# A change to a kernel

A Trainium2 kernel in raw Bass. Each change is traced through the code before it is run; then its result is given, and at the end why.

## The inputs

From the reference program:

~~~python
D_MODEL = 1024
BATCH = 1
SEQ = 512
DEPTH = 1
PLE_DIM = 256
GRID_W = 64
ATTN_HEAD_DIM = 64
ATTN_HEADS = (D_MODEL // 2) // ATTN_HEAD_DIM
ATTN_KV_HEADS = ATTN_HEADS // 4
RET_HEAD_DIM = 128
RET_HEADS = (D_MODEL // 2) // RET_HEAD_DIM
ATTN_Q_W = ATTN_HEADS * ATTN_HEAD_DIM
ATTN_KV_W = ATTN_KV_HEADS * ATTN_HEAD_DIM
RET_W = RET_HEADS * RET_HEAD_DIM
IN_SPLITS = (ATTN_Q_W, ATTN_KV_W, ATTN_KV_W, RET_W, RET_W, RET_W, RET_W, D_MODEL, D_MODEL)
IN_W = ATTN_Q_W + 2 * ATTN_KV_W + 4 * RET_W + 2 * D_MODEL
D_FF = 4 * D_MODEL
Q_BLOCK = 128
RET_CHUNK = 128
ROPE_THETA = 10000.0
NORM_EPS = 1e-6
GN_EPS = 1e-5
kernel_name = "hybrid_gqa_retention_gated_encoder"
_drawn_inputs = setup_inputs
def setup_inputs(seed: int = 0) -> dict:
    key = jax.random.key(seed)
    ks = jax.random.split(key, 20)
    f32 = jnp.float32
    def w(k, shape, fan_in):
        return jax.random.normal(k, shape, f32) * (fan_in ** -0.5)
    def gain(k, shape):
        return 1.0 + 0.05 * jax.random.normal(k, shape, f32)
    gamma0 = 1.0 - 2.0 ** (-5.0 - jnp.arange(RET_HEADS, dtype=f32))
    logit0 = jnp.log(gamma0) - jnp.log1p(-gamma0)
    decay_logit = logit0[None, None, :] + 0.05 * jax.random.normal(ks[5], (DEPTH, 2, RET_HEADS), f32)
    return {
        "x": jax.random.normal(ks[0], (BATCH, SEQ, D_MODEL), f32),
        "p": jax.random.normal(ks[1], (DEPTH, BATCH, SEQ, PLE_DIM), f32),
        "mix_norm": gain(ks[2], (DEPTH, D_MODEL)),
        "w_in": w(ks[3], (DEPTH, D_MODEL, IN_W), D_MODEL),
        "attn_q_norm": gain(ks[4], (DEPTH, ATTN_HEAD_DIM)),
        "attn_k_norm": gain(ks[6], (DEPTH, ATTN_HEAD_DIM)),
        "ret_decay_logit": decay_logit,
        "ret_norm_gain": gain(ks[7], (DEPTH, RET_W)),
        "w_attn_o": w(ks[8], (DEPTH, ATTN_Q_W, D_MODEL), ATTN_Q_W),
        "w_ret_o": w(ks[9], (DEPTH, RET_W, D_MODEL), RET_W),
        "w_out": w(ks[10], (DEPTH, D_MODEL, D_MODEL), D_MODEL),
        "mlp_norm": gain(ks[11], (DEPTH, D_MODEL)),
        "w_up": w(ks[12], (DEPTH, D_MODEL, D_FF), D_MODEL),
        "w_down": w(ks[13], (DEPTH, D_FF, D_MODEL), D_FF),
        "ple_norm": gain(ks[14], (DEPTH, D_MODEL)),
        "w_ple_gate": w(ks[15], (DEPTH, D_MODEL, D_MODEL), D_MODEL),
        "w_ple": w(ks[16], (DEPTH, PLE_DIM, D_MODEL), PLE_DIM),
        "final_norm": gain(ks[17], (D_MODEL,)),
    }
def setup_inputs(seed=0):
    import zlib
    import numpy as np
    out = dict(_drawn_inputs(seed))
    spreads = {}
    factors = {'attn_q_norm': 8.0, 'attn_k_norm': 8.0, 'ret_norm_gain': 3.557, 'ple_norm': 27.29}
    for name, (base, spread) in spreads.items():
        noise = np.random.default_rng([zlib.crc32(name.encode()), seed]).standard_normal(out[name].shape)
        drawn = base * np.exp(spread * noise) if base else spread * noise
        out[name] = __import__('jax').numpy.asarray(drawn.astype(out[name].dtype))
    for name, factor in factors.items():
        out[name] = (out[name] * factor).astype(out[name].dtype)
    return out
~~~

## The kernel

This version passes the check below. Parts that the changes do not touch are left out, as marked.

~~~python
from contextlib import ExitStack, contextmanager
import concourse.bass as bass
from concourse import mybir
ALU = mybir.AluOpType
ACT = mybir.ActivationFunctionType
AX = mybir.AxisListType
F32 = mybir.dt.float32
F32R = mybir.dt.float32r
I32 = mybir.dt.int32
P = 128
D = 1024
SEQ = 512
PLE = 256
FF = 4 * D
C = 512
NT = SEQ // P
KD = D // P
HD = 64
NH = 8
KV = 2
RHD = 128
RH = 4
NORM_EPS = 1e-6
GN_EPS = 1e-5
# ... lines 25 to 33 stand in the diff
S_RO = S_AO + 4
S_OUT = S_RO + 4
S_UP0 = S_OUT + 8
S_MLP = S_UP0 + 4
# ... lines 38 to 44 left out
T_CR = T_SA + NT * HD // 2
T_SR = T_CR + NT * RHD // 2
T_END = T_SR + NT * RHD // 2
DELTA = SEQ + (NT - 1) * P
class Mark:
    def __init__(self, sem):
        self.sem, self.base, self.local = sem, 0, 0
    @property
    def value(self):
        return self.base + self.local
    def up(self):
        self.local += 1
        return self.value
@contextmanager
def counted(engine, count, marks):
    start = {m: m.value for m in marks}
    with engine.Fori(0, count) as i:
        for m, per in marks.items():
            m.base, m.local = i * per + start[m], 0
        yield i
        for m, per in marks.items():
            assert m.local == per, (m.sem, m.local, per)
    for m, per in marks.items():
        m.base, m.local = start[m] + count * per, 0
def build(nc, slabs, x_in, p_in, tables, delta_in, norms, q_gain, k_gain, ret_gain, fin_gain,
          decay, ple_spill, out):
    ctx = ExitStack()
    with ctx:
        sem = lambda name: ctx.enter_context(nc.semaphore(name))
        sb = lambda n, w, dt=F32: ctx.enter_context(nc.sbuf_tensor(n, [P, w], dt))
        ops = sb("ops", 24576, F32R)
        fp = sb("fp", 4096 + 8192 + 8192 + 2048 + 2048 + 896)
# ... lines 77 to 82 stand in the diff
            return t[:, a:a + n]
        w_hi = region(ops, 0, 4096).rearrange("p (s n) -> p s n", s=RING)
        w_lo = region(ops, 4096, 4096).rearrange("p (s n) -> p s n", s=RING)
        R1, R2 = 8192, 16384
        r1_hi = region(ops, R1, 4096).rearrange("p (k n) -> p k n", n=C)
# ... lines 88 to 95 stand in the diff
        prt_hi = region(ops, R2 + 4096, 2048).rearrange("p (k n) -> p k n", n=C)
        prt_lo = region(ops, R2 + 6144, 2048).rearrange("p (k n) -> p k n", n=C)
        rq_t = region(ops, R2, 1024).rearrange("p (s n) -> p s n", s=2)
        rk_t = region(ops, R2 + 1024, 1024).rearrange("p (s n) -> p s n", s=2)
        rv_st = region(ops, R2 + 2048, 1024).rearrange("p (t n) -> p t n", t=NT)
        at_hi, at_lo = prt_hi, prt_lo
        ry_hi = region(ops, R2, 2048).rearrange("p (k n) -> p k n", n=C)
        ry_lo = region(ops, R2 + 2048, 2048).rearrange("p (k n) -> p k n", n=C)
        f32 = lambda ap: ap.bitcast(F32)
        raw = region(fp, 0, 4096).rearrange("p (s n) -> p s n", s=RING)
        RR, GG = 4096, 12288
        ret = region(fp, RR, 8192).rearrange("p (c t n) -> p c t n", c=4, t=NT)
# ... lines 108 to 110 left out
        xs = region(fp, RR + 4096, 4096).rearrange("p (t n) -> p t n", t=NT)
        ple_r = region(fp, RR, 4096).rearrange("p (t n) -> p t n", t=NT)
        gate = region(fp, GG, 8192).rearrange("p (m n) -> p m n", n=C)
        q_raw = region(fp, GG, 2048).rearrange("p (t n) -> p t n", t=NT)
# ... lines 115 to 120 stand in the diff
        stage = region(fp, GG, 2048).rearrange("p (m n) -> p m n", n=C)
        fin_g = region(fp, GG + 2048, 1024)
        squares2 = region(fp, GG + 3072, 1024)
        out_sb = region(fp, GG + 4096, 4096).rearrange("p (t n) -> p t n", t=NT)
        sig = region(fp, GG + 4096, 4096).rearrange("p (c t n) -> p c t n", c=2, t=NT)
        PP = GG + 8192
        prob = region(fp, PP, 2048).rearrange("p (t n) -> p t n", t=NT)
        sc_f = region(fp, PP, 1024).rearrange("p (b n) -> p b n", b=2)
        r_rot = region(fp, PP, 1024).rearrange("p (c t n) -> p c t n", c=2, t=NT)
        delta = region(fp, PP + 1024, DELTA)
        ot = region(fp, PP + 2048, 2048).rearrange("p (k n) -> p k n", n=C)
        mask = region(fp, PP + 4096, DELTA)
# ... lines 133 to 135 left out
        cos_r = tab[:, T_CR:T_SR].rearrange("p (t d) -> p t d", t=NT)
        sin_r = tab[:, T_SR:T_END].rearrange("p (t d) -> p t d", t=NT)
        mix_g, mlp_g, ple_g = gains[:, 0:8], gains[:, 8:16], gains[:, 16:24]
        qg = gains[:, 24:88]
        kg = gains[:, 88:152]
# ... lines 141 to 145 left out
        hss = small[:, 12:20]
        hr = small[:, 20:28]
# ... lines 148 to 152 left out
        lg = small[:, 60:68]
# ... lines 154 to 157 left out
        otmp = rope_tmp[:, :]
# ... lines 159 to 163 left out
        s_drain = [sem(f"bank{b}_drained") for b in range(8)]
        s_ahi = sem("operand_hi_made")
# ... lines 166 to 176 left out
        s_rope = sem("roped")
        s_shift = sem("row_max_ready")
        s_prob = sem("probs_ready")
        s_otmp = sem("lo_half_copied")
        s_vst = sem("v_split")
        s_sct = sem("scores_split")
        s_mexp = sem("mask_exponent")
        s_mask = sem("mask_ready")
# ... lines 185 to 188 left out
        s_gs = sem("gate_sigmoid")
# ... lines 190 to 199 left out
        s_act = sem("act_steps")
        LOW = [0, 1, 2, 3]
        HIGH = [4, 5, 6, 7]
# ... lines 203 to 224 left out
        def _(pe):
# ... lines 226 to 241 left out
            def tile(s, j, kk, banks, x_hi, x_lo, k, k_end, tokens, n=C):
                used = slab_start(s) if kk == 0 else False
                cols = slice(kk * n, (kk + 1) * n)
                first, last = k == 0, k == k_end - 1
                for m, b in enumerate(banks):
                    if first:
                        begin(b)
                    wc = slice(kk * n + m * P, kk * n + (m + 1) * P)
                    xc = slice(m * P, (m + 1) * P)
                    done = b if last else None
                    if tokens:
                        three(ps[b][:, 0:n], x_hi[:, k, xc], x_lo[:, k, xc], w_hi[:, j, cols], w_lo[:, j, cols],
                              first, last, used and m == 0, done)
                    else:
                        three(ps[b][:, :], w_hi[:, j, wc], w_lo[:, j, wc], x_hi[:, k, :], x_lo[:, k, :],
                              first, last, used and m == 0, done)
            def slab(s, j, banks, x_hi, x_lo, k0, k_end, tokens, n=C):
                for kk in range(SLAB // n):
                    tile(s, j, kk, banks, x_hi, x_lo, k0 + kk, k_end, tokens, n)
            def turn(b, src):
                begin(b)
                for n in range(4):
                    m = pe.transpose(ps[b][:, n * P:(n + 1) * P], src(n), ident)
                m.then_inc(s_fill[b], 1)
# ... lines 266 to 270 left out
            turn_x(p_sb, 0, [4, 5])
            for b in (4, 5):
                pe.wait_ge(s_drain[b], fill[b].value)
            slab(S_PLE0, 0, LOW, pt_hi, pt_lo, 0, 2, True)
# ... lines 275 to 289 stand in the diff
                    b = HIGH[qt]
                    begin(b)
                    lhs = q_st[:, e, qt * P:(qt + 1) * P]
                    pe.matmul(ps[b][:, :], lhs, k_st[:, g, 0, :], start=True, stop=False)
                    pe.matmul(ps[b][:, :], lhs, k_st[:, g, 1, :], start=False, stop=True).then_inc(s_fill[b], 1)
            def turn_probs():
                for kt in range(NT):
                    b = HIGH[kt]
                    begin(b)
                    for qt in range(NT):
                        if kt == 0:
                            pe.wait_ge(s_prob, prob_m.up())
# ... lines 302 to 314 left out
            def attention(s0, pair, g):
                def half(n):
                    j = n // 2
                    tile(s0 + j, j, n % 2, LOW, r1_hi, r1_lo, n, KD, True)
                pe.wait_ge(s_rope, rope_m.up())
# ... lines 320 to 329 left out
                half(4)
                scores(1, g)
                half(5)
                half(6)
# ... lines 334 to 340 stand in the diff
                with counted(pe, 2, at_marks) as i:
                    attention(S_RET + 8 * g + i * 4, 2 * g + i, g)
            vst_m, sct_m = Mark(s_vst), Mark(s_sct)
            rr_m = Mark(s_rope)
            rr_m.local = rope_m.value
            re_marks = {fill[0]: 1, fill[1]: 1, fill[2]: 1, fill[3]: 1, fill[4]: 2, fill[5]: 2, fill[6]: 2,
                        fill[7]: 2, vst_m: 1, sct_m: 4, rr_m: 2}
            with counted(pe, RH, re_marks) as u:
                s0 = S_GATE + u * 4
                def half(n):
# ... lines 351 to 354 left out
                for b, c in ((4, 0), (5, 1)):
                    pe.wait_ge(s_rope, rr_m.up())
# ... lines 357 to 368 left out
                pe.wait_ge(s_vst, vst_m.up())
                for b in (6, 7):
                    begin(b)
                    for e in range(2):
                        it = 2 * (b - 6) + e
                        for jt in range(NT):
                            if it == 0:
                                pe.wait_ge(s_sct, sct_m.up())
# ... lines 377 to 382 left out
                half(7)
            def project(s, banks, x_hi, x_lo, k_end, tokens, ready=None):
                for j in range(k_end // 2):
                    if ready:
# ... lines 387 to 399 stand in the diff
                for j in range(k_end // 2):
                    if j == k_end // 2 - 1:
                        for b in HIGH:
                            pe.wait_ge(s_drain[b], fill[b].value)
                        turn_x(xs, 0, HIGH)
                    slab(s + j, (s + j) % RING, LOW, x_hi, x_lo, 2 * j, k_end, True)
            def chunk_from_turns(s, tokens):
                for j in range(4):
                    for n in (2 * j, 2 * j + 1):
                        if n == 2:
                            for b in LOW:
                                pe.wait_ge(s_drain[b], fill[b].value)
                            turn_x(xs, 4, LOW)
                        if n == 0:
                            for b in HIGH:
                                pe.wait_ge(s_drain[b], fill[b].value)
                        if n >= 4:
                            pe.wait_ge(s_drain[LOW[n - 4]], fill[LOW[n - 4]].value)
# ... lines 418 to 421 left out
            def down(s, slot, banks, first):
                for j in range(2):
                    if first:
                        for _ in range(2):
                            hid_m.up()
                        pe.wait_ge(s_hids, hid_m.value)
# ... lines 428 to 444 left out
        def _(act):
            fill = [Mark(s_fill[b]) for b in range(8)]
            ahi = Mark(s_ahi)
            steps = Mark(s_act)
            def ahead(s, slot):
                s3, n = s + 3, (slot + 3) % RING
                turn_of = s3 // RING + 1 if isinstance(s3, int) else None
                act.wait_ge(s_slab[n], 16 * turn_of)
                if not (isinstance(s, int) and s < 1):
                    act.wait_ge(s_used, s)
                act.activation(w_hi[:, n, :], raw[:, n, :], ACT.Copy).then_inc(s_hi, 1)
# ... lines 456 to 461 left out
            def filled(b):
                act.wait_ge(s_fill[b], fill[b].up())
            def skip(b):
                fill[b].up()
            def hi(dst, src, scale=1.0):
                ahi.up()
                return act.activation(dst, src, ACT.Copy, scale=scale).then_inc(s_ahi, 1)
            def drained(b, ins):
                ins.then_inc(s_drain[b], 1)
            act.dma_start(tab[:, :], tables).then_inc(s_tab, 16)
            act.dma_start(gains[:, 0:24], norms).then_inc(s_tab, 16)
            act.dma_start(qg, q_gain.partition_broadcast(P)).then_inc(s_tab, 16)
            act.dma_start(kg, k_gain.partition_broadcast(P)).then_inc(s_tab, 16)
# ... lines 475 to 481 left out
            for t in range(NT):
# ... lines 483 to 485 left out
                act.activation(squares, x0[:, t, :], ACT.Square, accum_out=ss[:, t:t + 1]).then_inc(s_ss, 1)
            act.wait_ge(s_dexp, 1)
            act.activation(lt[:, 1, :], lt[:, 0, :], ACT.Exp).then_inc(s_du, 1)
# ... lines 489 to 492 left out
            for t in range(NT):
                filled(t)
                if t % 2 == 0:
                    drained(t, act.copy(ple_w[:, t, 0:C], ps[t][:, :]))
            act.wait_ge(s_tab, 16 * 6)
# ... lines 498 to 531 stand in the diff
                    b = HIGH[qt]
                    filled(b)
                    act.wait_ge(s_shift, shift_m.up())
                    drained(b, act.activation(prob[:, qt, :], ps[b][:, :], ACT.Exp, bias=nb[:, qt:qt + 1],
                                              scale=HD ** -0.5, accum_out=den[:, qt:qt + 1]))
            def split_probs():
                for kt in range(NT):
                    filled(HIGH[kt])
# ... lines 540 to 546 stand in the diff
                    if t % 2 == 0:
                        drained(t, act.copy(ret[:, bass.ds(c, 1), t, :].rearrange("p a n -> p (a n)"), ps[t][:, :]))
            at_marks = {fill[0]: 1, fill[1]: 1, fill[2]: 1, fill[3]: 1, fill[4]: 5, fill[5]: 4, fill[6]: 4,
                        fill[7]: 6, ahi: 10, shift_m: 8}
# ... lines 551 to 568 left out
            act.dma_start(delta, delta_in).then_inc(s_dlt, 16)
            mexp_m = Mark(s_mexp)
            re_marks = {fill[0]: 1, fill[1]: 1, fill[2]: 1, fill[3]: 1, fill[4]: 2, fill[5]: 2, fill[6]: 2,
                        fill[7]: 2, ahi: 7, mexp_m: 1}
            with counted(act, RH, re_marks) as u:
# ... lines 574 to 580 stand in the diff
                    hi(dst[:, 0, :], ps[b][:, :])
                ahead_in(S_GATE, u, 4, 2, 2)
                for jt, b in enumerate((6, 7, 4, 5)):
                    skip(b)
                    act.wait_ge(s_drain[b], fill[b].value)
                    hi(prt_hi[:, jt, :], sc_f[:, jt % 2, :])
                ahead_in(S_GATE, u, 4, 3, 3)
                for b in (6, 7):
                    filled(b)
                    act.copy(otmp[:, (b - 6) * 256:(b - 5) * 256].rearrange("p (e n) -> p e n", e=2),
                             ps[b][:, :].rearrange("p (e s n) -> p e s n", e=2, s=2)[:, :, 1, :]).then_inc(s_otmp, 1)
                for m in LOW:
                    filled(m)
                    drained(m, act.copy(gate[:, bass.ds(u * 4 + m, 1), :].rearrange("p a n -> p (a n)"),
# ... lines 595 to 597 left out
            for t in range(NT):
                act.activation(ret[:, 1, t, :], ret[:, 3, t, :], ACT.Sigmoid).then_inc(s_rgs, 1)
            for b in LOW:
                act.wait_ge(s_drain[b], fill[b].value)
            for j in range(2):
# ... lines 603 to 622 stand in the diff
                    skip(HIGH[m] if j == 1 else LOW[m - 4])
                    act.wait_ge(s_mg, m + 1)
                    hi(r1_hi[:, m, :], merged[:, m, :])
            for b in HIGH:
# ... lines 627 to 630 left out
            act.dma_start(region(fp, RR, 4096), ple_spill).then_inc(s_pler, 16)
# ... lines 632 to 694 left out
            for c, banks in ((0, HIGH), (1, LOW)):
                for t in range(NT):
                    filled(banks[t])
                    drained(banks[t], act.activation(sig[:, c, t, :], ps[banks[t]][:, :], ACT.Sigmoid,
                                                     scale=rstd[:, t:t + 1]))
# ... lines 700 to 708 left out
        def _(dve):
            fill = [Mark(s_fill[b]) for b in range(8)]
            ahi = Mark(s_ahi)
            steps = Mark(s_dve)
            roped = Mark(s_rope)
            def filled(b):
                dve.wait_ge(s_fill[b], fill[b].up())
            def skip(b):
                fill[b].up()
            def step(ins):
                ins.then_inc(s_dve, 1)
                steps.up()
            def settle():
                dve.wait_ge(s_dve, steps.value)
            def carry_waits():
                step(dve.memset(small[:, 152:153], 0.0))
            def lo(dst, src, hi_part):
                dve.wait_ge(s_ahi, ahi.up())
                return dve.tensor_tensor(dst, src, f32(hi_part), ALU.subtract)
            def rsqrt(dst, src):
                n = dst.shape[-1]
                t = nwt[:, 0:n]
                step(dve.tensor_scalar(dst.bitcast(I32), src.bitcast(I32), -0.5, 1597463007.0, ALU.mult, ALU.add))
                settle()
                for _ in range(4):
                    step(dve.tensor_tensor(t, dst, dst, ALU.mult))
                    settle()
                    step(dve.scalar_tensor_tensor(t, t, -0.5, src, ALU.mult, ALU.mult))
                    settle()
                    step(dve.scalar_tensor_tensor(dst, t, 1.5, dst, ALU.add, ALU.mult))
                    settle()
            def rope(o1, o2, x1, x2, cos, sin, shape):
                n = 1
                for v in shape[1:]:
                    n *= v
                def buf(k):
                    v = rope_tmp[:, k * n:(k + 1) * n]
                    if len(shape) == 4:
# ... lines 747 to 780 stand in the diff
            dve.tensor_tensor(lt[:, 0, :], dec, lt[:, 2, :], ALU.min).then_inc(s_dexp, 1)
            for k, b in ((0, 4), (1, 5)):
                filled(b)
                lo(pt_lo[:, k, :], ps[b][:, :], pt_hi[:, k, :]).then_inc(s_drain[b], 1)
# ... lines 785 to 790 left out
            for t in range(NT):
                filled(t)
                if t % 2:
                    dve.tensor_copy(ple_w[:, t, 0:C], ps[t][:, :]).then_inc(s_drain[t], 1)
            def split_turned(dst_lo, dst_hi, k0, banks, gain):
                for n, b in enumerate(banks):
                    filled(b)
                    dve.wait_ge(s_ahi, ahi.up())
# ... lines 799 to 819 left out
            step(dve.tensor_scalar(w_, dec, 0.0, None, ALU.min))
            settle()
            step(dve.scalar_tensor_tensor(lg, q_, -2.0, w_, ALU.mult, ALU.add))
            settle()
# ... lines 824 to 856 stand in the diff
                for qt in range(NT):
                    b = HIGH[qt]
                    filled(b)
                    step(dve.tensor_reduce(mx[:, qt:qt + 1], ps[b][:, :], AX.X, ALU.max))
# ... lines 861 to 870 left out
            def split_probs():
                for kt in range(NT):
                    b = HIGH[kt]
                    filled(b)
                    lo(prt_lo[:, kt, :], ps[b][:, :], prt_hi[:, kt, :]).then_inc(s_drain[b], 1)
            def join(pair, rows):
# ... lines 877 to 883 stand in the diff
                    if t % 2:
                        dve.tensor_copy(ret[:, bass.ds(c, 1), t, :].rearrange("p a n -> p (a n)"), ps[t][:, :])\
                           .then_inc(s_drain[t], 1)
            def attention(g, pair, last):
                filled(4)
                dve.wait_ge(s_ahi, ahi.up())
                step(dve.tensor_tensor(q_st[HD:P, 0, :], ps[4][0:HD, :], f32(q_st[0:HD, 0, :]), ALU.subtract))
                dve.wait_ge(s_ahi, ahi.up())
# ... lines 892 to 907 stand in the diff
            with counted(dve, 2, at_marks) as i:
                attention(0, i, False)
            attention(1, 2, False)
            attention(1, 3, True)
            for b in LOW:
                dve.wait_ge(s_drain[b], fill[b].value)
# ... lines 914 to 936 stand in the diff
                    lo(dst[:, 1, :], ps[b][:, :], dst[:, 0, :]).then_inc(s_drain[b], 1)
                dve.wait_ge(s_mask, mask_m.up())
                def finish(jt):
                    lo(prt_lo[:, jt, :], sc_f[:, jt % 2, :], prt_hi[:, jt, :]).then_inc(s_sct, 1)
                for jt, b in enumerate((6, 7, 4, 5)):
                    filled(b)
                    if jt >= 2:
                        dve.wait_ge(s_sct, u * 4 + jt - 1)
# ... lines 945 to 950 left out
                for b in (6, 7):
                    filled(b)
                    dve.wait_ge(s_otmp, otmp_m.up())
                    dve.tensor_tensor(ret[:, 0, 2 * (b - 6):2 * (b - 6) + 2, hc],
                                      ps[b][:, :].rearrange("p (e s n) -> p e s n", e=2, s=2)[:, :, 0, :],
                                      otmp[:, (b - 6) * 256:(b - 5) * 256].rearrange("p (e n) -> p e n", e=2),
                                      ALU.add).then_inc(s_drain[b], 1)
# ... lines 958 to 963 stand in the diff
                carry_waits()
                for t in range(NT):
                    step(dve.bn_aggr(mv[:, t, :], bst[:, t, :]))
# ... lines 967 to 970 left out
                for t in range(NT):
                    step(dve.tensor_scalar(ret[:, 0, t, hc], ret[:, 0, t, hc], mv[:, t, 0:1], rstd[:, t:t + 1],
                                           ALU.subtract, ALU.mult))
                settle()
                gb = rg_g[:, hc].unsqueeze(1).to_broadcast([P, NT, RHD])
# ... lines 976 to 1001 stand in the diff
                dve.wait_ge(s_gs, 8 + m + 1)
                dve.tensor_tensor(gate[:, 8 + m, :], ps[b][:, :], gate[:, 8 + m, :], ALU.mult)\
                   .then_inc(s_drain[b], 1)
                dve.wait_ge(s_drain[b], fill[b].value)
                dve.tensor_tensor(merged[:, m, :], gate[:, m, :], gate[:, 8 + m, :], ALU.add).then_inc(s_mg, 1)
            def merge_lo(m):
                lo(r1_lo[:, m, :], merged[:, m, :], r1_hi[:, m, :]).then_inc(s_mgs, 1)
# ... lines 1009 to 1013 left out
            def add_columns(c, banks):
                for t in range(NT):
# ... lines 1016 to 1018 left out
                    dve.tensor_tensor(xc, xc, ps[b][:, :], ALU.add).then_inc(s_drain[b], 1)
# ... lines 1020 to 1064 left out
            for c, banks in ((0, HIGH), (1, LOW)):
                for t in range(NT):
# ... lines 1067 to 1073 left out
                    ins = dve.tensor_tensor(xc, xc, sg, ALU.add)
                    if c:
                        ins.then_inc(s_xf, 1)
# ... lines 1077 to 1086 left out
def shape_tables():
    import numpy as np
    def rope(head_dim):
        n = head_dim // 4
        freqs = np.float32(10000.0) ** (-np.arange(n, dtype=np.float32) / np.float32(n))
        pos = np.arange(SEQ)
        row, col = (pos // 64).astype(np.float32), (pos % 64).astype(np.float32)
        ang = np.concatenate([row[:, None] * freqs, col[:, None] * freqs], axis=-1).astype(np.float32)
        tiles = lambda a: a.reshape(NT, P, -1).transpose(1, 0, 2).reshape(P, -1)
        return tiles(np.cos(ang)), tiles(np.sin(ang))
    tables = np.concatenate([np.eye(P, dtype=np.float32), *rope(HD), *rope(RHD)], axis=1).astype(np.float32)
    delta = (np.arange(DELTA)[None, :] - (NT - 1) * P - np.arange(P)[:, None]).astype(np.float32)
    return tables, delta
def slabs_of(w, width):
    per = SLAB // width
    k = w.shape[0] // P
    return w.reshape(k // per, per, P, width).transpose(0, 2, 1, 3).reshape(k // per, P, SLAB)
def pack(w_in, w_attn_o, w_ret_o, w_out, w_up, w_down, w_ple_gate, w_ple):
    import numpy as np
# ... lines 1106 to 1112 stand in the diff
    for f in range(NF):
        if f + 1 < NF:
            parts.append(cols(w_up, (f + 1) * C))
        parts += [cols(w_down[f * C:(f + 1) * C], n * C) for n in range(2)]
    parts += [cols(w_ple_gate, n * C) for n in range(2)]
    return np.concatenate(parts)
def kernel(**inputs):
# ... lines 1120 to 1123 left out
    tables, delta = shape_tables()
# ... lines 1125 to 1140 left out
~~~

## The check

Each version is built for the chip and then run in the instruction-level simulator with its race detector on. The run must end, and the outputs must be finite and agree with the reference within bounds. A version can fail by a data race, a semaphore race, a deadlock, NaN or inf, wrong values, a read of memory that it has not written, or a refusal by the build. The simulator fills memory that was never written with NaN and refuses most reads of bytes that still belong to an earlier tile.

## Change 1, to the kernel above

~~~diff
--- before.py
+++ after.py
@@ -25,9 +25,9 @@
 RING = 4
 SLAB = 1024
 S_PLE0 = 0
-S_AQ = S_PLE0 + 1
-S_AKV = S_AQ + 4
-S_PLE1 = S_AKV + 2
+S_AKV = S_PLE0 + 1
+S_AQ = S_AKV + 2
+S_PLE1 = S_AQ + 4
 S_RET = S_PLE1 + 1
 S_GATE = S_RET + 16
 S_AO = S_GATE + 16
@@ -77,6 +77,7 @@
         tab = sb("tab", T_END)
         gains = sb("gains", 24 + HD + HD + RH * RHD + 2 * RH)
         rope_tmp = sb("rope_tmp", 512)
+        mtmp = sb("mtmp", P)[:, :]
         small = sb("small", 256)
         ps = [ctx.enter_context(nc.psum_tensor(f"bank{b}", [P, C], F32)) for b in range(8)]
         def region(t, a, n):
@@ -88,8 +89,8 @@
         r1_lo = region(ops, R1 + 4096, 4096).rearrange("p (k n) -> p k n", n=C)
         xt_hi = region(ops, R2, 4096).rearrange("p (k n) -> p k n", n=C)
         xt_lo = region(ops, R2 + 4096, 4096).rearrange("p (k n) -> p k n", n=C)
-        pt_hi = region(ops, R2, 1024).rearrange("p (k n) -> p k n", n=C)
-        pt_lo = region(ops, R2 + 1024, 1024).rearrange("p (k n) -> p k n", n=C)
+        pt_hi = region(ops, R2 + 4096, 1024).rearrange("p (k n) -> p k n", n=C)
+        pt_lo = region(ops, R2 + 5120, 1024).rearrange("p (k n) -> p k n", n=C)
         q_st = region(ops, R2, 1024).rearrange("p (h n) -> p h n", h=2)
         k_st = region(ops, R2 + 1024, 2048).rearrange("p (g s n) -> p g s n", g=KV, s=2)
         v_st = region(ops, R2 + 3072, 1024).rearrange("p (g t n) -> p g t n", g=KV, t=NT)
@@ -115,6 +116,7 @@
         k_raw = region(fp, GG + 2048, 512).rearrange("p (t n) -> p t n", t=NT)
         p_sb = region(fp, GG + 4096, 1024).rearrange("p (t n) -> p t n", t=NT)
         squares = region(fp, GG + 5120, 1024)
+        otmp_a = squares[:, 0:C]
         q_sq = region(fp, GG + 6144, 512).rearrange("p (t n) -> p t n", t=NT)
         q_rot = region(fp, GG + 6656, 512).rearrange("p (t n) -> p t n", t=NT)
         k_rot = region(fp, GG + 7168, 512).rearrange("p (t n) -> p t n", t=NT)
@@ -275,15 +277,16 @@
             pe.wait_ge(s_xn, NT)
             turn_x(x0, 0, HIGH)
             turn_x(x0, 4, HIGH)
+            before = [fill[b].value - 1 for b in HIGH]
+            for k in range(KD):
+                b = HIGH[k % 4]
+                pe.wait_ge(s_drain[b], before[k % 4] + (k >= 4))
+                tile(S_AKV + k // 4, (S_AKV + k // 4) % RING, k % 4, LOW, r1_hi, r1_lo, k, KD, True, n=2 * KV * HD)
             for j in range(4):
-                for b in (HIGH[2 * j % 4], HIGH[(2 * j + 1) % 4]):
-                    pe.wait_ge(s_drain[b], fill[b].value - (1 if j < 2 else 0))
-                slab(S_AQ + j, (S_AQ + j) % RING, LOW, r1_hi, r1_lo, 2 * j, KD, True)
-            for j in range(2):
-                slab(S_AKV + j, (S_AKV + j) % RING, HIGH, r1_hi, r1_lo, 4 * j, KD, True, n=2 * KV * HD)
+                slab(S_AQ + j, (S_AQ + j) % RING, HIGH, r1_hi, r1_lo, 2 * j, KD, True)
+            pe.wait_ge(s_rope, 1)
+            turn(3, lambda t: k_rot[:, t, :])
             slab(S_PLE1, S_PLE1 % RING, LOW, pt_hi, pt_lo, 0, 2, True)
-            pe.wait_ge(s_rope, 2)
-            turn(5, lambda t: k_rot[:, t, :])
             prob_m = Mark(s_prob)
             def scores(e, g):
                 for qt in range(NT):
@@ -334,7 +337,6 @@
                 turn_probs()
                 half(7)
                 values(g)
-            pe.wait_ge(s_drain[5], fill[5].value)
             at_marks = {fill[0]: 1, fill[1]: 1, fill[2]: 1, fill[3]: 1, fill[4]: 5, fill[5]: 4, fill[6]: 4,
                         fill[7]: 6, prob_m: 8, rope_m: 1}
             for g in range(KV):
@@ -387,13 +389,13 @@
                         ready(2 * j)
                     slab(s + j, (s + j) % RING, banks, x_hi, x_lo, 2 * j, k_end, tokens)
             project(S_AO, LOW, at_hi, at_lo, 4, False, lambda k: pe.wait_ge(s_osp, k + 2))
+            project(S_AO + 2, HIGH, at_hi, at_lo, 4, False)
             pe.wait_ge(s_ry, NT)
             for k in range(4):
-                turn(HIGH[k], lambda t, k=k: ret[:, 0, t, k * P:(k + 1) * P])
-            project(S_AO + 2, LOW, at_hi, at_lo, 4, False)
-            for b in HIGH:
-                pe.wait_ge(s_drain[b], fill[b].value)
-            project(S_RO, HIGH, ry_hi, ry_lo, 4, False)
+                turn(LOW[k], lambda t, k=k: ret[:, 0, t, k * P:(k + 1) * P])
+            for k in range(4):
+                pe.wait_ge(s_drain[LOW[k]], fill[LOW[k]].value)
+                tile(S_RO + k // 2, (S_RO + k // 2) % RING, k % 2, HIGH, ry_hi, ry_lo, k, 4, False)
             project(S_RO + 2, LOW, ry_hi, ry_lo, 4, False)
             project(S_OUT, HIGH, r1_hi, r1_lo, KD, True, lambda k: pe.wait_ge(s_mgs, k + 2))
             def chunk_and_turn(s, x_hi, x_lo, k_end):
@@ -498,34 +500,34 @@
             for k in range(KD):
                 filled(HIGH[k % 4])
                 hi(r1_hi[:, k, :], ps[HIGH[k % 4]][:, :], scale=mix_g[:, k:k + 1])
+            for j in range(2):
+                ahead(S_AKV + j, (S_AKV + j) % RING)
+            for t in range(NT):
+                filled(t)
+                act.copy(k_raw[:, t, :], ps[t][:, 0:P]).then_inc(s_act, 1)
+                steps.up()
+                hi(v_st[:, :, t, 0:HD], ps[t][:, P:2 * P].rearrange("p (g d) -> p g d", g=KV))
             for j in range(4):
                 ahead(S_AQ + j, (S_AQ + j) % RING)
             for t in range(NT):
-                filled(t)
-                if t % 2 == 0:
-                    drained(t, act.copy(q_raw[:, t, :], ps[t][:, :]))
-            for j in range(2):
-                ahead(S_AKV + j, (S_AKV + j) % RING)
-            for t in range(NT):
                 b = HIGH[t]
                 filled(b)
-                act.copy(k_raw[:, t, :], ps[b][:, 0:P]).then_inc(s_act, 1)
-                steps.up()
-                hi(v_st[:, :, t, 0:HD], ps[b][:, P:2 * P].rearrange("p (g d) -> p g d", g=KV))
+                if t % 2 == 0:
+                    drained(b, act.copy(q_raw[:, t, :], ps[b][:, :]))
+            filled(3)
+            hi(k_st[0:HD, 0, 0, :], ps[3][0:HD, :])
+            hi(k_st[HD:P, 1, 0, :], ps[3][HD:P, :])
+            act.copy(k_st[HD:P, 0, 0, :], ps[3][0:HD, :]).then_inc(s_act, 1)
+            act.copy(k_st[0:HD, 1, 0, :], ps[3][HD:P, :]).then_inc(s_act, 1)
+            steps.local += 2
             ahead(S_PLE1, S_PLE1 % RING)
             for t in range(NT):
                 filled(t)
                 if t % 2 == 0:
                     drained(t, act.copy(ple_w[:, t, C:2 * C], ps[t][:, :]))
             for t in range(NT):
-                act.wait_ge(s_drain[t], 3)
+                act.wait_ge(s_drain[t], fill[t].value)
             act.dma_start(ple_spill, region(fp, RR + 4096, 4096)).then_inc(s_spill, 16)
-            filled(5)
-            hi(k_st[0:HD, 0, 0, :], ps[5][0:HD, :])
-            hi(k_st[HD:P, 1, 0, :], ps[5][HD:P, :])
-            act.copy(k_st[HD:P, 0, 0, :], ps[5][0:HD, :]).then_inc(s_act, 1)
-            act.copy(k_st[0:HD, 1, 0, :], ps[5][HD:P, :]).then_inc(s_act, 1)
-            steps.local += 2
             shift_m = Mark(s_shift)
             def soft():
                 for qt in range(NT):
@@ -540,7 +542,7 @@
                     hi(prt_hi[:, kt, :], ps[HIGH[kt]][:, :])
             def low_half():
                 filled(7)
-                act.copy(otmp[0:HD, :], ps[7][HD:P, :]).then_inc(s_otmp, 1)
+                act.copy(otmp_a[0:HD, :], ps[7][HD:P, :]).then_inc(s_otmp, 1)
             def drain_ret(c):
                 for t in range(NT):
                     filled(t)
@@ -574,7 +576,10 @@
                 ahead_in(S_GATE, u, 4, 0, 0)
                 hi(rv_st[:, :, 0:P], ret[:, 2, :, bass.ds(u * P, P)])
                 act.wait_ge(s_mexp, mexp_m.up())
-                act.activation(mask, mask, ACT.Exp).then_inc(s_mask, 1)
+                diag = (NT - 1) * P
+                act.activation(mask[:, 0:diag], delta[:, 0:diag], ACT.Exp, scale=lg[:, bass.ds(u + RH, 1)])
+                act.activation(mask[:, diag + P:DELTA], delta[:, diag + P:DELTA], ACT.Exp, scale=lg[:, bass.ds(u, 1)])
+                act.activation(mask[:, diag:diag + P], mask[:, diag:diag + P], ACT.Exp).then_inc(s_mask, 1)
                 ahead_in(S_GATE, u, 4, 1, 1)
                 for b, dst in ((4, rq_t), (5, rk_t)):
                     filled(b)
@@ -603,20 +608,20 @@
                 ahead(S_AO + j, (S_AO + j) % RING)
                 for m in range(4 * j, 4 * j + 4):
                     act.activation(gate[:, m, :], gate[:, m, :], ACT.Sigmoid).then_inc(s_gs, 1)
-            for b in LOW:
+            for b in LOW + HIGH:
                 skip(b)
+            ahead(S_AO + 2, (S_AO + 2) % RING)
+            for m in range(8, 12):
+                act.activation(gate[:, m, :], gate[:, m, :], ACT.Sigmoid).then_inc(s_gs, 1)
+            ahead(S_AO + 3, (S_AO + 3) % RING)
+            for m in range(12, 16):
+                act.activation(gate[:, m, :], gate[:, m, :], ACT.Sigmoid).then_inc(s_gs, 1)
             for k in range(4):
-                filled(HIGH[k])
-                hi(ry_hi[:, k, :], ps[HIGH[k]][:, :])
+                filled(LOW[k])
+                hi(ry_hi[:, k, :], ps[LOW[k]][:, :])
             act.wait_ge(s_rgs, NT)
             act.wait_ge(s_ry, NT)
             act.dma_start(xs, x_in.rearrange("(t p) n -> p t n", p=P)).then_inc(s_xr, 16)
-            for j in range(2):
-                ahead(S_AO + 2 + j, (S_AO + 2 + j) % RING)
-            for m in range(8, 16):
-                act.activation(gate[:, m, :], gate[:, m, :], ACT.Sigmoid).then_inc(s_gs, 1)
-            for b in LOW:
-                skip(b)
             for j in range(4):
                 ahead(S_RO + j, (S_RO + j) % RING)
                 for m in ((0, 1, 2, 3) if j == 1 else (4, 5, 6, 7) if j == 3 else ()):
@@ -747,34 +752,43 @@
                         return v.rearrange("p (t h d) -> p t h d", t=shape[1], h=shape[2])
                     return v.rearrange("p (t d) -> p t d", t=shape[1])
                 a, b = buf(0), buf(1)
-                step(dve.tensor_tensor(a, x1, sin, ALU.mult))
-                step(dve.tensor_tensor(b, x2, sin, ALU.mult))
-                step(dve.tensor_tensor(o1, x1, cos, ALU.mult))
-                step(dve.tensor_tensor(o2, x2, cos, ALU.mult))
-                settle()
-                step(dve.tensor_tensor(o1, o1, b, ALU.subtract))
-                return dve.tensor_tensor(o2, o2, a, ALU.add)
-            def heads_ready(dst, v, gain):
+                def first():
+                    step(dve.tensor_tensor(a, x1, sin, ALU.mult))
+                    step(dve.tensor_tensor(b, x2, sin, ALU.mult))
+                    step(dve.tensor_tensor(o1, x1, cos, ALU.mult))
+                    step(dve.tensor_tensor(o2, x2, cos, ALU.mult))
+                def last():
+                    step(dve.tensor_tensor(o1, o1, b, ALU.subtract))
+                    return dve.tensor_tensor(o2, o2, a, ALU.add)
+                return first, last
+            def head_steps(dst, v, gain):
+                half = HD // 2
                 dv = dst.rearrange("p t (h d) -> p t h d", h=2)
                 hv = v.rearrange("p t (h d) -> p t h d", h=2)
-                step(dve.tensor_tensor(q_sq, v, v, ALU.mult))
-                settle()
-                step(dve.tensor_reduce(hss, q_sq.rearrange("p t (h d) -> p (t h) d", h=2), AX.X, ALU.add))
-                settle()
-                step(dve.tensor_scalar(hss, hss, 1.0 / HD, NORM_EPS, ALU.mult, ALU.add))
-                settle()
-                rsqrt(hr, hss)
-                r = hr.rearrange("p (t h) -> p t h", h=2).unsqueeze(3).to_broadcast([P, NT, 2, HD])
-                step(dve.tensor_tensor(hv, hv, r, ALU.mult))
-                settle()
-                g = gain.unsqueeze(1).unsqueeze(1).to_broadcast([P, NT, 2, HD])
-                step(dve.tensor_tensor(hv, hv, g, ALU.mult))
-                settle()
-                half = HD // 2
                 c = cos_a.unsqueeze(2).to_broadcast([P, NT, 2, half])
                 s = sin_a.unsqueeze(2).to_broadcast([P, NT, 2, half])
-                rope(dv[:, :, :, 0:half], dv[:, :, :, half:HD], hv[:, :, :, 0:half], hv[:, :, :, half:HD], c, s, [P, NT, 2, half]).then_inc(s_rope, 1)
-                dve.wait_ge(s_rope, roped.up())
+                def mean_squares():
+                    dve.wait_ge(s_rope, roped.value)
+                    step(dve.tensor_tensor(q_sq, v, v, ALU.mult))
+                    settle()
+                    step(dve.tensor_reduce(hss, q_sq.rearrange("p t (h d) -> p (t h) d", h=2), AX.X, ALU.add))
+                    settle()
+                    step(dve.tensor_scalar(hss, hss, 1.0 / HD, NORM_EPS, ALU.mult, ALU.add))
+                    settle()
+                def scale():
+                    r = hr.rearrange("p (t h) -> p t h", h=2).unsqueeze(3).to_broadcast([P, NT, 2, HD])
+                    step(dve.tensor_tensor(hv, hv, r, ALU.mult))
+                    settle()
+                    g = gain.unsqueeze(1).unsqueeze(1).to_broadcast([P, NT, 2, HD])
+                    step(dve.tensor_tensor(hv, hv, g, ALU.mult))
+                    settle()
+                first, last = rope(dv[:, :, :, 0:half], dv[:, :, :, half:HD], hv[:, :, :, 0:half],
+                                   hv[:, :, :, half:HD], c, s, [P, NT, 2, half])
+                def rotate():
+                    settle()
+                    last().then_inc(s_rope, 1)
+                    roped.up()
+                return mean_squares, lambda: rsqrt(hr, hss), scale, first, rotate
             dve.wait_ge(s_tab, 16 * 6)
             step(dve.tensor_scalar(lt[:, 2, :], dec, -1.0, None, ALU.mult))
             settle()
@@ -824,33 +838,35 @@
             step(dve.tensor_scalar(lg[:, RH:2 * RH], lg[:, RH:2 * RH], -1.0, None, ALU.mult))
             for t in range(NT):
                 filled(t)
-                if t % 2:
-                    dve.tensor_copy(q_raw[:, t, :], ps[t][:, :]).then_inc(s_drain[t], 1)
-            for t in range(NT):
-                dve.wait_ge(s_drain[t], 2)
-            heads_ready(q_rot, q_raw[:, :, 0:P], qg)
-            a_steps = 0
+                dve.wait_ge(s_act, t + 1)
+                lo(v_st[:, :, t, HD:P], ps[t][:, P:2 * P].rearrange("p (g d) -> p g d", g=KV), v_st[:, :, t, 0:HD])\
+                    .then_inc(s_drain[t], 1)
+            for part in head_steps(k_rot, k_raw, kg):
+                part()
             for t in range(NT):
                 b = HIGH[t]
                 filled(b)
-                a_steps += 1
-                dve.wait_ge(s_act, a_steps)
-                lo(v_st[:, :, t, HD:P], ps[b][:, P:2 * P].rearrange("p (g d) -> p g d", g=KV), v_st[:, :, t, 0:HD])\
-                    .then_inc(s_drain[b], 1)
+                if t % 2:
+                    dve.tensor_copy(q_raw[:, t, :], ps[b][:, :]).then_inc(s_drain[b], 1)
+            for b in HIGH:
+                dve.wait_ge(s_drain[b], fill[b].value)
+            parts = head_steps(q_rot, q_raw[:, :, 0:P], qg)
+            parts[0]()
+            filled(3)
+            dve.wait_ge(s_act, NT + 2)
+            for g, rows, other in ((0, slice(0, HD), slice(HD, P)), (1, slice(HD, P), slice(0, HD))):
+                dve.wait_ge(s_ahi, ahi.up())
+                step(dve.tensor_tensor(k_st[rows, g, 1, :], ps[3][rows, :], f32(k_st[rows, g, 0, :]), ALU.subtract))
+                ins = dve.tensor_tensor(k_st[other, g, 1, :], ps[3][rows, :], f32(k_st[rows, g, 0, :]), ALU.subtract)
+                if g == 0:
+                    step(ins)
+            ins.then_inc(s_drain[3], 1)
+            for part in parts[1:]:
+                part()
             for t in range(NT):
                 filled(t)
                 if t % 2:
                     dve.tensor_copy(ple_w[:, t, C:2 * C], ps[t][:, :]).then_inc(s_drain[t], 1)
-            heads_ready(k_rot, k_raw, kg)
-            filled(5)
-            dve.wait_ge(s_act, a_steps + 2)
-            for g, rows, other in ((0, slice(0, HD), slice(HD, P)), (1, slice(HD, P), slice(0, HD))):
-                dve.wait_ge(s_ahi, ahi.up())
-                step(dve.tensor_tensor(k_st[rows, g, 1, :], ps[5][rows, :], f32(k_st[rows, g, 0, :]), ALU.subtract))
-                ins = dve.tensor_tensor(k_st[other, g, 1, :], ps[5][rows, :], f32(k_st[rows, g, 0, :]), ALU.subtract)
-                if g == 0:
-                    step(ins)
-            ins.then_inc(s_drain[5], 1)
             otmp_m = Mark(s_otmp)
             def soft():
                 n0 = []
@@ -877,7 +893,7 @@
                 filled(7)
                 dve.wait_ge(s_otmp, otmp_m.up())
                 dve.tensor_tensor(ot[rows, bass.ds(pair, 1), :].rearrange("p a n -> p (a n)"),
-                                  ps[7][0:HD, :], otmp[0:HD, :], ALU.add).then_inc(s_drain[7], 1)
+                                  ps[7][0:HD, :], otmp_a[0:HD, :], ALU.add).then_inc(s_drain[7], 1)
             def drain_ret(c):
                 for t in range(NT):
                     filled(t)
@@ -892,16 +908,22 @@
                 settle()
                 dve.tensor_tensor(q_st[0:HD, 1, :], ps[4][HD:P, :], f32(q_st[HD:P, 1, :]), ALU.subtract)\
                    .then_inc(s_drain[4], 1)
+                if last:
+                    parts = [lambda: None] * 5
+                else:
+                    parts = head_steps(q_rot, q_raw[:, :, bass.ds((pair + 1) * P, P)], qg)
                 soft()
+                parts[0]()
                 split_probs()
+                parts[1]()
                 join(pair, slice(0, HD))
+                parts[2]()
                 soft()
+                parts[3]()
                 split_probs()
+                parts[4]()
                 drain_ret(pair)
                 join(pair, slice(HD, P))
-                if not last:
-                    dve.wait_ge(s_drain[7], fill[7].value)
-                    heads_ready(q_rot, q_raw[:, :, bass.ds((pair + 1) * P, P)], qg)
             HEADS_STEPS = 3 + 13 + 2 + 5
             at_marks = {fill[0]: 1, fill[1]: 1, fill[2]: 1, fill[3]: 1, fill[4]: 5, fill[5]: 4, fill[6]: 4,
                         fill[7]: 6, ahi: 10, otmp_m: 2, roped: 1, steps: 1 + 16 + HEADS_STEPS}
@@ -914,23 +936,25 @@
             dve.wait_ge(s_drain[7], fill[7].value)
             dve.wait_ge(s_dlt, 16)
             mask_m = Mark(s_mask)
-            re_marks = {fill[0]: 1, fill[1]: 1, fill[2]: 1, fill[3]: 1, fill[4]: 2, fill[5]: 2, fill[6]: 2,
-                        fill[7]: 2, ahi: 7, otmp_m: 2, mask_m: 1, roped: 2,
-                        steps: 2 + 10 + 4 + 4 + 2 + 1 + 13 + 4 + 2}
-            with counted(dve, RH, re_marks) as u:
-                hc = bass.ds(u * P, P)
-                half = RHD // 2
-                step(dve.tensor_scalar(mask, delta, 0.0, lg[:, bass.ds(u, 1)], ALU.max, ALU.mult))
-                step(dve.tensor_scalar(region(fp, PP, DELTA), delta, 0.0, lg[:, bass.ds(u + RH, 1)], ALU.min, ALU.mult))
-                settle()
-                dve.tensor_tensor(mask, mask, region(fp, PP, DELTA), ALU.add).then_inc(s_mexp, 1)
-                dve.wait_ge(s_mexp, u + 1)
+            half = RHD // 2
+            def rotate_heads(u):
+                dve.wait_ge(s_sct, u * NT)
                 for c in (0, 1):
                     v = ret[:, c, :, :]
-                    ins = rope(r_rot[:, c, :, 0:half], r_rot[:, c, :, half:RHD], v[:, :, bass.ds(u * P, half)], v[:, :, bass.ds(u * P + half, half)], cos_r, sin_r,
-                               [P, NT, half])
-                    ins.then_inc(s_rope, 1)
+                    first, last = rope(r_rot[:, c, :, 0:half], r_rot[:, c, :, half:RHD], v[:, :, bass.ds(u * P, half)],
+                                       v[:, :, bass.ds(u * P + half, half)], cos_r, sin_r, [P, NT, half])
+                    first()
+                    settle()
+                    last().then_inc(s_rope, 1)
                     dve.wait_ge(s_rope, roped.up())
+            def decays(u):
+                diag = slice((NT - 1) * P, NT * P)
+                step(dve.tensor_scalar(mask[:, diag], delta[:, diag], 0.0, lg[:, bass.ds(u, 1)], ALU.max, ALU.mult))
+                step(dve.tensor_scalar(mtmp, delta[:, diag], 0.0, lg[:, bass.ds(u + RH, 1)], ALU.min, ALU.mult))
+                settle()
+                dve.tensor_tensor(mask[:, diag], mask[:, diag], mtmp, ALU.add).then_inc(s_mexp, 1)
+            def head(u):
+                hc = bass.ds(u * P, P)
                 lo(rv_st[:, :, P:2 * P], ret[:, 2, :, hc], rv_st[:, :, 0:P]).then_inc(s_vst, 1)
                 for b, dst in ((4, rq_t), (5, rk_t)):
                     filled(b)
@@ -958,6 +982,10 @@
                 for b in (6, 7):
                     dve.wait_ge(s_drain[b], fill[b].value)
                 carry_waits()
+                for m in LOW:
+                    skip(m)
+            def group_norm(u):
+                hc = bass.ds(u * P, P)
                 for t in range(NT):
                     step(dve.bn_stats(bst[:, t, :], ret[:, 0, t, hc]))
                 settle()
@@ -976,26 +1004,35 @@
                 step(dve.tensor_tensor(ret[:, 0, :, hc], ret[:, 0, :, hc], gb, ALU.mult))
                 settle()
                 step(dve.tensor_tensor(ret[:, 0, :, hc], ret[:, 0, :, hc], ret[:, 3, :, hc], ALU.mult))
-                for m in LOW:
-                    skip(m)
-            settle()
+            re_marks = {fill[0]: 1, fill[1]: 1, fill[2]: 1, fill[3]: 1, fill[4]: 2, fill[5]: 2, fill[6]: 2,
+                        fill[7]: 2, ahi: 7, otmp_m: 2, mask_m: 1, roped: 2,
+                        steps: 2 + 10 + 4 + 4 + 2 + 1 + 13 + 4 + 2}
+            decays(0)
+            rotate_heads(0)
+            head(0)
+            with counted(dve, RH - 1, re_marks) as i:
+                rotate_heads(i + 1)
+                decays(i + 1)
+                group_norm(i)
+                head(i + 1)
             for k in range(4):
                 lo(at_lo[:, k, :], ot[:, k, :], at_hi[:, k, :]).then_inc(s_osp, 1)
+            group_norm(RH - 1)
+            settle()
             for t in range(NT):
                 dve.wait_ge(s_rgs, t + 1)
                 dve.tensor_tensor(ret[:, 0, t, :], ret[:, 0, t, :], ret[:, 1, t, :], ALU.mult).then_inc(s_ry, 1)
             def attn_branch(ms):
                 for m in ms:
-                    b = LOW[m % 4]
+                    b = m
                     filled(b)
                     dve.wait_ge(s_gs, m + 1)
                     dve.tensor_tensor(gate[:, m, :], ps[b][:, :], gate[:, m, :], ALU.mult).then_inc(s_drain[b], 1)
-            attn_branch(range(4))
+            attn_branch(range(8))
             for k in range(4):
-                filled(HIGH[k])
-                lo(ry_lo[:, k, :], ps[HIGH[k]][:, :], ry_hi[:, k, :]).then_inc(s_drain[HIGH[k]], 1)
-            attn_branch(range(4, 8))
-            for b in LOW:
+                filled(LOW[k])
+                lo(ry_lo[:, k, :], ps[LOW[k]][:, :], ry_hi[:, k, :]).then_inc(s_drain[LOW[k]], 1)
+            for b in LOW + HIGH:
                 dve.wait_ge(s_drain[b], fill[b].value)
             def merge(m, b):
                 filled(b)
@@ -1106,7 +1143,7 @@
     a = NH * HD
     kv = 2 * KV * HD
     cols = lambda w, c: slabs_of(w[:, c:c + C], C)
-    parts = [cols(w_ple, 0), cols(w_in, 0), slabs_of(w_in[:, a:a + kv], kv), cols(w_ple, C)]
+    parts = [cols(w_ple, 0), slabs_of(w_in[:, a:a + kv], kv), cols(w_in, 0), cols(w_ple, C)]
     parts += [cols(w_in, a + kv + n * C) for n in range(8)]
     parts += [cols(w, n * C) for w in (w_attn_o, w_ret_o, w_out) for n in range(2)]
     parts += [cols(w_up, 0)]
~~~

### Trace

1. Hunks in order.
 - Slab constants: S_AKV=1..2, S_AQ=3..6, S_PLE1=7, S_RET still 8.
 - New SBUF `mtmp` (128 fp32); `pt_hi`/`pt_lo` move to R2+4096 and R2+5120; `otmp_a` is the first 512 columns of `squares`.
 - PE: AKV runs first into LOW, AQ into HIGH, k turn in bank 3, PLE1 after it; the explicit wait on `s_drain[5]` goes.
 - PE tail: S_AO+2 into HIGH, ret turns into LOW, S_RO tile by tile.
 - ACT: the same reorderings, `low_half` into `otmp_a`, the mask in three Exp pieces, gate sigmoids reordered.
 - DVE: rope and heads split into parts, interleaved in attention; the retention loop peeled into `decays`, `rotate_heads`, `head`, `group_norm`, with RH-1 trips; `attn_branch` over banks 0..7.
 - `pack` swaps the same two parts.

2. Slabs and space. `parts` gives w_ple (1 slab), kv (8 k-tiles at 4 per slab = 2), q (4), w_ple (1), matching 0,1,3,7. Bytes per partition: ops 98304, fp 25472*4=101888, gains 672*4=2688, rope_tmp 2048, small 1024, mtmp 512. The tables appear to be 896*4=3584 (T_SA's line is left out). Sum 210048. The Trainium skill's SBUF page puts about 208 KiB as usable, so about 2,800 remain.

3. PE on AKV. After two `turn_x` calls into HIGH, `before` is F-1. k=0..3 wait for F-1 drains, k=4..7 for F, on bank HIGH[k%4]. k=0: slab 1, kk 0; k=5: slab 2, kk 1; k=7: kk 3, `last` since k_end=8. Columns 256 wide, 4 per 1024 slab. LOW reaches fill 2 in each bank. AQ then takes HIGH with `2 * j` up to k=7.

4. Who reads LOW fill 2? ACT copies k_raw (`s_act` 1..4), then `hi(v_st...)`. DVE waits `s_act` t+1 and the ahi count before `lo`, whose completion is the drain. ACT and DVE therefore never read one bank together, and the drain covers both ACT reads.

5. Is `k_rot` ready for the turn in bank 3? DVE runs five parts on k_raw after `s_act` reached 4; `rotate` raises s_rope to 1, and PE waits for 1. Bank 3 goes to fill 3. ACT makes two hi's and two copies (`s_act` 6); DVE waits NT+2=6 and two ahi values, and its final subtract increments drain 3. DVE's q `mean_squares` before this waits s_rope 1, so q_sq and hss are free.

6. The removed `s_drain[5]` wait ordered k_st's low parts before `scores`. PLE1 now uses LOW after the turn, so `begin(3)` must see bank 3 drained. The body of `begin` is left out; every bank reuse without an explicit drain wait, such as `turn_probs` after `scores`, goes through it. The ACT spill wait uses `fill[t].value`: 3,3,3,4, and the drains are PLE0, v, (k in bank 3), PLE1: 3,3,3,4. The counts agree.

7. Does pt survive until PLE1? k_st and v_st fill R2+1024..4095 earlier than PLE1; pt is now R2+4096..6143. The later writer of those columns is prt_hi, which ACT writes only after it passed PLE1's fills. No overlap in time.

8. Could ACT block on weights? `ahead(S_PLE1)` waits s_used 7. Even if slab 7 itself must have started, its first matmul is on bank 0 and does not need the `k_st` drain of bank 3, whose ACT inputs are in any case now issued before `ahead(S_PLE1)`. `ahead(S_AQ+3)` needs at most slab 6 started, HIGH being free. No cycle here.

9. Attention parts. Steps: mean 3, rsqrt 13, scale 2, first 4, rotate 1: 23 = 13+3+2+5. `roped` rises once per trip. For pair 0, `first` writes q_rot after `filled(4)` proved PE's turn of it complete. rope_tmp is used by parts 3 and 4 around joins; joins now use `otmp_a` at GG+5120..5631, clear of q_sq at GG+6144. That is why the `s_drain[7]` wait can leave. otmp_a is rewritten by ACT only after another bank 7 fill, which follows the preceding join's drain.

10. s_rope values: k 1, first q 2, then 3 for pair 1. Formerly q 1, k 2, then 3. The start of `rope_m` is left out, but the total before pair 0 is 2 in both orders.

11. The mask. delta[j] = j-384-p. Columns 0..383 are all negative: max term 0, so the exponent is delta*lg[u+RH]. Columns 512..895 are at least 1: delta*lg[u]. 384..511 keep the old formula through mtmp. An ACTIVATE takes a [128,1] scale, so the operand is legal. Only the third Exp increments s_mask; the skill's PSUM page gives ScalarE a strict FIFO queue, so the first two are ahead of it. ACT's delta and lg reads follow s_mexp, which follows DVE's wait `s_dlt` 16 and the settled lg.

12. Could ACT overwrite mask while DVE multiplies with it? decays(u) follows `dve.wait_ge(s_sct, u * NT)`; for u=1 that is 4, meaning all four `finish` subtractions of head 0 are complete, hence the products before them. The same wait frees sc_f for r_rot (both at PP), ACT's reads included because `lo` waited ahi. mtmp's previous read precedes s_mexp, then s_mask, which DVE waited for. The dropped `s_mexp` wait had guarded scratch at PP, which is no longer used.

13. Loop marks. Peeled: decays 2, rotate 10, head with its carry. A trip has 2+10+group_norm+head, one of each, so the total is the old 42; fill, ahi 7, roped 2 likewise. Trip i=0 waits s_sct 4, i=2 waits 12. group_norm(i) touches ret[:,0] columns of head i, rotate the columns of i+1; head's drain waits on banks 6,7 precede both. rope_tmp as otmp is also released by those waits.

14. Tail. After the loop DVE makes at_lo (ACT's hi's at the left-out lines precede), then group_norm(3), settle, s_ry. ACT's overwrite of ret[:,1] follows the last rotation; ret[:,3] is only read by both. PE: AO LOW, AO+2 HIGH, no s_gs needed, then turns into LOW after attn_branch 0..3. s_gs order 0..7, 8..11, 12..15 matches `m + 1`.

15. Does the tail cycle? `ahead(S_AO+3)` needs PE inside AO, which needs s_osp only, ahead of s_ry. ACT then takes LOW turns. ACT fills: LOW skip plus filled = 2, HIGH 1, as PE does. ry_hi/ry_lo at R2..4095 are clear of at_hi/at_lo. S_RO tile k waits for drain LOW[k], HIGH begins after branches 4..7. The xs DMA over ret[2..3] follows s_ry, hence group_norm(3). All closed.

16. No fault was found on the printed lines. The riskiest access is PE's reading of k_st after the lost `s_drain[5]` wait, closed by PLE1's `begin` on bank 3; next is ACT's mask write, closed by `dve.wait_ge(s_sct, u * NT)`. Left-out lines keep some doubt. The forecast is a pass.

Verdict before the run: it passes the check (chance of passing: 87 in 100).

### Result

The version passed the check.

## Why change 1 passed

A near version failed with a data race:

~~~text
RaceCondition: Single-core race (core 0)
WRITE(ops) without proper synchronization with prior op READ(ops) which is PE instruction #263, but this WRITE is only synchronized with PE instructions through #260.
Prior Instruction I-441 :  PE Matmult out=[dt.float32@bank0_set:[[512, 128], [1, 512]]] in=[dt.float32r@ops_set+3072:[[24576, 128], [1, 512]], dt.float32r@ops_set+17408:[[24576, 128], [1, 128]]] start_tensor_calc=False stop_tensor_calc=False tile_size=(128, 128) tile_position=(0, 0) 
[cut]
~~~

From that version to this one:

~~~diff
--- before.py
+++ after.py
@@ -90,6 +90,6 @@
         xt_hi = region(ops, R2, 4096).rearrange("p (k n) -> p k n", n=C)
         xt_lo = region(ops, R2 + 4096, 4096).rearrange("p (k n) -> p k n", n=C)
-        pt_hi = region(ops, R2, 1024).rearrange("p (k n) -> p k n", n=C)
-        pt_lo = region(ops, R2 + 1024, 1024).rearrange("p (k n) -> p k n", n=C)
+        pt_hi = region(ops, R2 + 4096, 1024).rearrange("p (k n) -> p k n", n=C)
+        pt_lo = region(ops, R2 + 5120, 1024).rearrange("p (k n) -> p k n", n=C)
         q_st = region(ops, R2, 1024).rearrange("p (h n) -> p h n", h=2)
         k_st = region(ops, R2 + 1024, 2048).rearrange("p (g s n) -> p g s n", g=KV, s=2)
~~~

The riskiest place is `slab(S_PLE1, ...)`, which the change puts after `turn(3, ...)` on PE. ACT and DVE write `k_st` once that turn has filled bank 3, while PE goes on to PLE1 with `pt_hi` and `pt_lo` as operands. No printed wait holds those writes until PLE1 ends.

Separate columns keep this right. `pt_hi` and `pt_lo` now fill ops columns 20480 to 22527, clear of `k_st` at 17408 to 19455. Their next tenant, `prt_hi`, is written by ACT only after its `filled(t)` loop over the PLE1 banks.

In the near version `pt_lo` began at R2 + 1024 = 17408, the first column of `k_st`. The message's prior read takes ops+17408, 128 columns, with ops+3072, which is `w_hi` slot 3 = 7 % 4, into bank0: a PLE1 matmul. The write was ordered only through PE #260, the read is #263. The writing instruction is cut; it is likely ACT's `hi(k_st[0:HD, 0, 0, :], ...)`.

In the earlier kernel both regions overlapped as well, but PE issued PLE1 before `turn(5, ...)`, whose fill released the `k_st` writes.

The rule, that a write must be ordered after an earlier read of the same bytes, comes from the message.

On a chip. No chip run of this version is shown, and a pass in the simulator leaves that open.

The trace in hindsight. The forecast was right. Step 7 decided it: it asks whether pt survives until PLE1 and gives the new columns R2+4096..6143.

Its words "k_st and v_st fill R2+1024..4095 earlier than PLE1" are false for `k_st`: those writes follow the bank 3 turn and may run beside PLE1. Separate columns, not time, protect them.

Step 12's "decays(u) follows" the s_sct wait is false for head 0, where `decays(0)` precedes `rotate_heads(0)`; no earlier head exists, so it is harmless.

Steps 6 and 16 rest on the left-out body of `begin`, step 8 on left-out slab signals, and step 9 partly on left-out attention lines. The pass settles these doubts for the simulator only. The 210048-byte sum recounts correctly.

To carry over. When a change moves a matmul past the instruction whose completion releases another engine's writes, compare the column ranges of its operands with those writes, because the old issue order may have been the only protection for aliased regions.
